# A change to a kernel

A Trainium2 kernel in Tile for eight cores. Each change is traced through the code before it is run; then its result is given, and at the end why.

## The inputs

From the reference program:

~~~python
D_MODEL = 1024
BATCH = 1
SEQ = 512
DEPTH = 2
GRID_W = 64
CTX_LEN = 256
MIX_W = D_MODEL
N_MIXERS = 4
GROUP_W = MIX_W // N_MIXERS
HEAD_DIM = 64
A_HEADS = GROUP_W // HEAD_DIM
A_KV_HEADS = A_HEADS // 2
A_WINDOW = 128
A_BLOCK = 128
B_CHUNK = 128
B_GROUPS = 4
B_GROUP_W = GROUP_W // B_GROUPS
C_POOLS = (2, 4, 8, 16)
C_GROUP_W = GROUP_W // len(C_POOLS)
D_HEADS = GROUP_W // HEAD_DIM
D_WIN_ROWS = 8
D_WIN_COLS = 16
FF_DIM = ((8 * D_MODEL + 3 * 256 - 1) // (3 * 256)) * 256
ROPE_BASE = 10000.0
NORM_EPS = 1e-6
NEG_INF = -1e30
IN_WIDTHS = (A_HEADS * HEAD_DIM, A_KV_HEADS * HEAD_DIM, A_KV_HEADS * HEAD_DIM,
             GROUP_W, GROUP_W,
             GROUP_W,
             D_HEADS * HEAD_DIM, D_HEADS * HEAD_DIM, D_HEADS * HEAD_DIM)
IN_TOTAL = sum(IN_WIDTHS)
kernel_name = "hymba_style_hybrid_dit_block"
_drawn_inputs = setup_float32
def setup_float32(seed: int = 0) -> dict:
    key = jax.random.key(0)
    ks = jax.random.split(key, 24)
    f32 = jnp.float32
    def nrm(k, shape, s):
        return jax.random.normal(k, shape, f32) * s
    D, L = D_MODEL, DEPTH
    return {
        "x": nrm(ks[0], (BATCH, SEQ, D), 1.0),
        "c": nrm(ks[1], (BATCH, D), 1.0),
        "ctx": nrm(ks[2], (BATCH, CTX_LEN, D), 1.0),
        "c_ctx": nrm(ks[3], (D,), 1.0),
        "w_mod": nrm(ks[4], (L, D, 6 * D), 0.5 * D ** -0.5),
        "b_mod": nrm(ks[5], (L, 6 * D), 0.02),
        "g_mix": 1.0 + nrm(ks[6], (L, D), 0.05),
        "g_ffn": 1.0 + nrm(ks[7], (L, D), 0.05),
        "w_in": nrm(ks[8], (L, D, IN_TOTAL), D ** -0.5),
        "w_out": nrm(ks[9], (L, MIX_W, D), MIX_W ** -0.5),
        "a_q_gain": 1.0 + nrm(ks[10], (L, HEAD_DIM), 0.05),
        "a_k_gain": 1.0 + nrm(ks[11], (L, HEAD_DIM), 0.05),
        "a_sink": nrm(ks[12], (L, A_HEADS), 0.5),
        "b_v_gain": 1.0 + nrm(ks[13], (L, GROUP_W), 0.05),
        "b_w_s": nrm(ks[14], (L, B_GROUPS, B_CHUNK, B_CHUNK), B_CHUNK ** -0.5),
        "b_b_s": 1.0 + nrm(ks[15], (L, B_GROUPS, B_CHUNK), 0.02),
        "c_w_pool": nrm(ks[16], (L, len(C_POOLS), C_GROUP_W, C_GROUP_W), C_GROUP_W ** -0.5),
        "c_scale": 1.0 + nrm(ks[17], (L, GROUP_W), 0.1),
        "d_q_gain": 1.0 + nrm(ks[18], (L, HEAD_DIM), 0.05),
        "d_k_gain": 1.0 + nrm(ks[19], (L, HEAD_DIM), 0.05),
        "d_rpb": nrm(ks[20], (L, D_HEADS, 2 * D_WIN_ROWS - 1, 2 * D_WIN_COLS - 1), 0.1),
        "w_gate": nrm(ks[21], (L, D, FF_DIM), D ** -0.5),
        "w_up": nrm(ks[22], (L, D, FF_DIM), D ** -0.5),
        "w_down": nrm(ks[23], (L, FF_DIM, D), FF_DIM ** -0.5),
    }
def setup_float32(seed=0):
    import zlib
    import numpy as np
    out = dict(_drawn_inputs(seed))
    spreads = {}
    factors = {'ctx': 2.943,
     'g_mix': 3.296,
     'g_ffn': 2.693,
     'a_q_gain': 8.0,
     'a_k_gain': 8.0,
     'a_sink': 8.0,
     'b_v_gain': 7.296,
     'b_b_s': 8.0,
     'c_scale': 3.061,
     'd_q_gain': 8.0,
     'd_k_gain': 8.0,
     'd_rpb': 39.765}
    for name, (base, spread) in spreads.items():
        noise = np.random.default_rng([zlib.crc32(name.encode()), seed]).standard_normal(out[name].shape)
        drawn = base * np.exp(spread * noise) if base else spread * noise
        out[name] = __import__('jax').numpy.asarray(drawn.astype(out[name].dtype))
    for name, factor in factors.items():
        out[name] = (out[name] * factor).astype(out[name].dtype)
    return out
def setup_inputs():
    return {k: jnp.asarray(v).astype(jnp.bfloat16) for k, v in setup_float32(0).items()}
~~~

## The kernel

This version passes the check below. Parts that the changes do not touch are left out, as marked.

~~~python
import numpy as np
import concourse.bass as bass
from concourse import mybir
BF = mybir.dt.bfloat16
F32 = mybir.dt.float32
AF = mybir.ActivationFunctionType
OP = mybir.AluOpType
AXL = mybir.AxisListType
AX = ("core_a", "core_b", "hbm")
GRP = [list(range(8))]
NEG = -1e30
def input_shard_spec():
# ... lines 13 to 25 left out
def _tables():
# ... lines 27 to 45 left out
    for d in range(128):
        dd = d % 64
# ... lines 48 to 55 left out
    add = np.zeros((2, 128, 896))
    add[0] = np.where(np.abs(j[None, :] - 384 - p[:, None]) <= 128, 0.0, NEG)
# ... lines 58 to 62 left out
    add[1] = np.where(ok, 0.0, NEG)
# ... lines 64 to 76 left out
    pc = np.zeros((8, 128, 8), np.float32)
# ... lines 78 to 86 left out
def kernel(tc, ins, outs):
    nc = tc.nc
    T = {k: nc.inline_tensor(v, name="tab_" + k) for k, v in _tables().items()}
    from contextlib import ExitStack
    with ExitStack() as es:
        W = es.enter_context(tc.sbuf_pool(name="W", bufs=1))
        A = es.enter_context(tc.sbuf_pool(name="A", bufs=1))
        A2 = es.enter_context(tc.sbuf_pool(name="A2", bufs=2))
        PB = es.enter_context(tc.psum_pool(name="PB", bufs=2))
        PP = es.enter_context(tc.psum_pool(name="PP", bufs=2))
        PC = es.enter_context(tc.psum_pool(name="PC", bufs=2))
        dram = es.enter_context(tc.tile_pool(name="dram", bufs=1, space=bass.MemoryType.DRAM))
        def big():
            return PB.tile([128, 1024], F32, name="S")
        def sp(dt=F32):
            return PP.tile([128, 512 if dt == F32 else 1024], dt, name="pt")
        def sc(dt=F32):
            return PC.tile([128, 512 if dt == F32 else 1024], dt, name="bc")
        def exch(pairs, mode, stream=None, after=()):
            with ExitStack() as st:
                for t in after:
                    st.enter_context(tc.issue_after(t.ins))
                with tc.collective(replica_groups=GRP, shared_outs=[o for o, _, _ in pairs], sems=len(pairs), stream=stream) as cc:
# ... lines 110 to 115 left out
        gate = [None]
        def ld(out, in_, eng=None):
            d = (eng or nc.sync).dma_start(out=out, in_=in_)
            if gate[0] is not None:
                tc.add_manual_dep(d.ins, gate[0].ins.name, SYNC, reason="bulk load behind the exchange")
            return d
        pidS = nc.sync.partition_id()
        pidT = nc.tensor.partition_id()
        pidG = nc.gpsimd.partition_id()
        typ = pidS // 4
# ... lines 126 to 128 left out
        wm0 = W.tile([128, 6144], BF, name="wm0", tag="wm")
        nc.sync.dma_start(out=wm0[:, 0:2048], in_=ins["w_mod"][0, :, 0:2048])
        cst = W.tile([128, 896], BF, name="cst")
        nc.scalar.dma_start(out=cst[:], in_=T["cst"][:, :])
        ident, ones, oblk, flip, rot = [cst[:, i * 128:(i + 1) * 128] for i in range(5)]
        sel = cst[0:4, 640:896].rearrange("p (a b) -> p a b", a=2)
        xsh = W.tile([96, 1024], BF, name="xsh")
# ... lines 136 to 144 stand in the diff
        band = W.tile([128, 4, 96], BF, name="band")
        msk = W.tile([128, 2, 896], BF, name="msk")
        mulT, addT = msk[:, 0, :], msk[:, 1, :]
        vec2r = W.tile([16, 128], BF, name="vec2r")
        wqkv = [W.tile([128, 8, 192], BF, name=f"wqkv{l}") for l in range(2)]
        wbc = {}
        wo = {}
# ... lines 152 to 165 left out
        def load_qkv(l):
            wi = ins["w_in"][l].rearrange("(k p) f -> p k f", p=128)
            ld(wqkv[l][:, :, 0:64], wi[:, :, bass.ds(qoff, 64)])
            ld(wqkv[l][:, :, 64:128], wi[:, :, bass.ds(koff, 64)])
            ld(wqkv[l][:, :, 128:192], wi[:, :, bass.ds(voff, 64)])
        def load_uv(l):
            wbc[l] = W.tile([128, 8, 768], BF, name=f"wbc{l}", tag="wbc")
# ... lines 173 to 179 left out
        def load_rT(l, eng):
            for r2 in range(2):
                o = l * 2048 + (1 - r2) * 128
                src = scr[o:o + 1]
                src = bass.AP(tensor=src.tensor, offset=src.offset, ap=[[1, 64], [128, 14], [1, 64]])
# ... lines 185 to 195 left out
        def load_out(l):
            wo[l] = W.tile([128, 8, 1024], BF, name=f"wo{l}", tag="wo")
            w = ins["w_out"][l]
            ld(wo[l][:, 4:8, :], w[256:768, :].rearrange("(k p) n -> p k n", p=128))
            for half, base in ((0, 0), (1, 768)):
                v = w[base:base + 256, :].rearrange("(R j p) n -> j R p n", R=4, j=4)
                for j in range(4):
                    ld(wo[l][half * 64:(half + 1) * 64, j, :], v[j])
        def load_gu(l):
            ld(wg[l][:], ins["w_gate"][l].rearrange("(k p) f -> p k f", p=128))
            ld(wu[l][:], ins["w_up"][l].rearrange("(k p) f -> p k f", p=128))
        def load_dn(l):
            ld(wd[l][:, 0:2, :], ins["w_down"][l][0:256].rearrange("(k p) f -> p k f", p=128))
# ... lines 209 to 224 stand in the diff
        es.enter_context(tc.manual_schedule(engines={ENG.PE, ENG.Activation, ENG.DVE, ENG.SP}))
        one1 = W.tile([128, 64], BF, name="one1")
        nc.vector.memset(one1[:], 1.0)
        epst = W.tile([128, 1], F32, name="epst")
        nc.vector.memset(epst[:], 1e-6)
        act = nc.scalar.activation
        V = nc.vector
        mm = nc.tensor.matmul
        def lnexp():
            return nc.scalar.preload_act_table_set("natural_log_exp_and_others")
        HS = [slice(0, 4), slice(4, 8)]
        last = [None]
        def send(pairs, mode, stream=None):
            last[0] = exch(pairs, mode, stream, after=[last[0]] if last[0] is not None else ())
# ... lines 239 to 249 stand in the diff
            return mg, send([(mg[:], mp[:], "R p f -> S p R f")], "repeat", stream="m")
        def mod_finish(l, mg, s0, s1):
            n = (s1 - s0) * 8
            md = mod[l][:, s0:s1].rearrange("p s k v -> p (s k v)")
            V.tensor_reduce(md, mg[:].rearrange("p r f -> p f r"), AXL.X, OP.add)
            mv = mod[l][:, s0:s1].rearrange("p s k v -> p (s k) v")
# ... lines 256 to 262 left out
        def bc(l, s, v, n, h):
            return mod[l][:, s, 4 * h:4 * h + 4, v].unsqueeze(2).to_broadcast([128, 4, n])
        class Norm:
            def __init__(self, l, xt, n, s_sh, s_sc, tag, pads=False, early=False):
                self.l, self.xt, self.n, self.s_sh, self.s_sc, self.tag, self.pads, self.early = l, xt, n, s_sh, s_sc, tag, pads, early
                self.v = 0 if n == 64 else 1
                self.a = A.tile([128, 8, n], F32, name=f"na{self.v}")
                self.sq = A.tile([128, 8, n], BF, name=f"sq{self.v}")
                self.r = A2.tile([128, n], F32, name=f"r{self.v}")
                self.hT = A.tile([128, 8, n], BF, name=f"hT{tag}")
            def half(self, h):
                ks = HS[h]
                act(self.sq[:, ks], self.xt[:, ks], AF.Square)
                if not self.early:
                    e = nc.gpsimd if self.v == 0 else nc.vector
                    e.tensor_tensor(self.a[:, ks], self.xt[:, ks], bc(self.l, self.s_sc, self.v, self.n, h), OP.mult)
            def sums(self):
                ps = sc() if self.n == 64 else sp()
                for k in range(8):
                    mm(ps[:, 0:self.n], ones, self.sq[:, k, :], start=k == 0, stop=k == 7)
                act(self.r[:], ps[:, 0:self.n], AF.Ln, bias=epst[:])
                act(self.r[:], self.r[:], AF.Exp, scale=-0.5)
            def rb(self):
# ... lines 286 to 289 left out
            def fin(self):
                n, v = self.n, self.v
                H = [A.tile([128, 4, 16 + 8 * n], BF, name=f"H{self.tag}{h}") for h in range(2)]
                prs = []
# ... lines 294 to 301 left out
                tr = send(prs, "repeat", stream="c" if v else None)
                return self.hT, H, tr
        vec2 = W.tile([128, 16], F32, name="vec2")
        def prep_gain(l, d):
# ... lines 306 to 314 left out
        def prep_bias(l, d):
# ... lines 316 to 321 left out
            TT = W.tile([128, 896], BF, name=f"TT{l}")
# ... lines 323 to 325 left out
        def prep_bc(l, d):
            wsT = W.tile([128, 4, 96], BF, name=f"wsT{l}")
            tp = sc(BF)
# ... lines 329 to 332 left out
            ps = sc()
            for gp in range(2):
                mm(ps[:, gp * 96:(gp + 1) * 96], sel[:, gp, :], bsr[l][:], start=True, stop=True)
            V.tensor_copy(bsb[:].rearrange("p g t -> p (g t)"), ps[:, 0:192])
            d.update(wsT=wsT, bsb=bsb)
        class QK:
            def __init__(self, l, H, n, pr, tag):
# ... lines 340 to 346 stand in the diff
                self.k = A.tile([64, Tn], BF, name=f"kT{tag}")
                if n == 64:
# ... lines 349 to 355 stand in the diff
            def square(self, i):
                c = slice(256 * i, 256 * i + 256)
                act(self.sq[:, c], self.p(i), AF.Square)
                if self.n == 64:
                    nc.scalar.copy(self.qn[:, c], self.p(i))
# ... lines 361 to 368 stand in the diff
                act(self.sd[:, c], ss[:, 256:512], AF.Ln, bias=epst[:])
                act(self.sd[:, c], self.sd[:, c], AF.Exp, scale=-0.5)
            def rope(self, i):
                c = slice(256 * i, 256 * i + 256)
                t2 = A2.tile([128, 256], F32, name="t2")
                V.tensor_tensor(t2[:], self.ss[i][:, 0:256], sinT[:, c], OP.mult)
                V.tensor_tensor(self.t1[:, c], self.t1[:, c], t2[:], OP.add)
            def fin(self, i):
                c = slice(256 * i, 256 * i + 256)
                if self.n == 64:
                    V.tensor_tensor(self.k[:, c], self.t1[64:128, c], self.sd[64:128, c], OP.mult)
                    V.tensor_tensor(self.q[:, c], self.t1[0:64, c], self.sd[0:64, c], OP.mult)
                else:
                    gq = self.pr["gq"]
                    V.scalar_tensor_tensor(self.k[:, c], self.p(i)[64:128], gq[64:128], self.sd[64:128, c], OP.mult, OP.mult)
                    V.scalar_tensor_tensor(self.q[:, c], self.p(i)[0:64], gq[0:64], self.sd[0:64, c], OP.mult, OP.mult)
        def v_proj(l, H, n, tag, pool=None):
            nt = 8 * n // 128
            ps = (pool or sp)()
            for t in range(nt):
                for k in range(8):
                    mm(ps[:, t * 64:(t + 1) * 64], H[k // 4][:, k % 4, 8 + 128 * t:136 + 128 * t],
                       wqkv[l][:, k, 128:192], start=k == 0, stop=k == 7)
            v = A.tile([128, nt, 64], BF, name=f"v{tag}")
            V.tensor_copy(v[:].rearrange("p a b -> p (a b)"), ps[:, 0:nt * 64])
            return v
        class Att:
            def __init__(self, pr, q, kts, vts, TT, asrc, n):
                self.pr, self.q, self.kts, self.vts, self.TT, self.asrc, self.n = pr, q, kts, vts, TT, asrc, n
                self.nk = sum(w for _, w in kts)
                self.S_, self.st, self.P, self.pt, self.PT, self.D, self.rb = {}, {}, {}, {}, {}, {}, {}
            def S(self, i, js=None):
                if i not in self.S_:
                    self.S_[i] = big()
                S = self.S_[i]
                o = 0
                for j, (kT, w) in enumerate(self.kts):
                    if js is None or j in js:
                        hasb = self.TT is not None and j == 0
                        if hasb:
                            b0 = 384 - 128 * i
                            mm(S[:, o:o + w], flip, self.TT[:, b0:b0 + w], start=True, stop=False)
# ... lines 411 to 414 left out
            def sm(self, i):
                S, nk = self.S_[i], self.nk
                st = self.st[i] = A2.tile([128, 4], F32, name="st")
                V.tensor_reduce(st[:, 0:1], S[:, 0:nk + 1], AXL.X, OP.max, negate=True)
                P = self.P[i] = A2.tile([128, nk + 1], BF, name=f"P{self.n}")
                act(P[:], S[:, 0:nk + 1], AF.Exp, bias=st[:, 0:1], accum_out=st[:, 1:2])
            def T(self, i):
                nk = self.nk
                nkt = nk // 128
                st, S = self.st[i], self.S_[i]
                V.reciprocal(st[:, 2:3], st[:, 1:2])
                D = A2.tile([128, 128], BF, name="D")
                V.tensor_scalar_mul(D[:], ident, st[:, 2:3])
                pt = sp(BF)
                PT = self.PT[i] = A2.tile([128, nkt, 128], BF, name=f"PT{self.n}")
                hk = nkt // 2
                P = self.P[i]
                for kt in range(nkt):
                    nc.tensor.transpose(pt[:, kt * 128:(kt + 1) * 128], P[:, kt * 128:(kt + 1) * 128], ident)
                mm(S[0:64, 896:1024], one1[:], D[:], start=True, stop=True)
                pv = pt[:, 0:nk].rearrange("p (a b) -> p a b", b=128)
                V.tensor_copy(PT[:, 0:hk], pv[:, 0:hk])
                rb = self.rb[i] = A2.tile([64, 128], F32, name="rb")
                nc.scalar.copy(rb[:], S[0:64, 896:1024])
                nc.scalar.copy(PT[:, hk:nkt], pv[:, hk:nkt])
            def pv(self, i):
                nd = 128 // self.n
                ps = sp()
                for kt, (v, vi) in enumerate(self.vts):
                    mm(ps[0:64, 0:128], v[:, vi, :], self.PT[i][:, kt, :], start=kt == 0, stop=kt == len(self.vts) - 1)
                V.tensor_tensor(self.asrc[:, i * nd:(i + 1) * nd, :], ps[0:64, 0:128].rearrange("p (s t) -> p s t", s=nd),
                                self.rb[i][:].rearrange("p (s t) -> p s t", s=nd), OP.mult)
            def send(self, tag):
                att = A.tile([128, 4, self.n], BF, name=f"att{tag}", tag=f"att{self.n}")
                tr = send([(att[:], self.asrc[:], "R (j p) S t -> S (R p) j t")], "rearrange", stream="c" if self.n == 32 else None)
                return att, tr
        class Mix:
            def __init__(self, l, pr, streams):
                self.l, self.pr, self.streams = l, pr, streams
                self.Wd = sum(n for _, _, n in streams)
                self.offs = [sum(n for _, _, n in streams[:j]) for j in range(len(streams))]
                self.gv = A.tile([128, 2, 256], F32, name="gv")
# ... lines 457 to 462 stand in the diff
                o = self.offs[j]
                dv = 2 if n == 64 else 4
                for k in range(8):
                    mm(self.vps[:, j * 256:j * 256 + 256], H[k // 4][:, k % 4, bass.ds((pidT // dv) * 128 + 8, 128)],
                       wbc[l][:, k, 256:512], start=k == 0, stop=k == 7)
                for m in range(2):
                    for k in range(8):
                        mm(self.ups[:, m * 96 + o:m * 96 + o + n], wbc[l][:, k, m * 128:(m + 1) * 128], hT[:, k, :], start=k == 0, stop=k == 7)
            def gelu(self):
                ns, Wd = len(self.streams), self.Wd
# ... lines 473 to 489 stand in the diff
                for j in range(len(self.streams)):
                    bs = A.tile([128, 6], F32, name=f"bst{j}")
                    V.bn_stats(bs[:], self.gv[:, j])
                    mv = A.tile([128, 4], F32, name=f"bmv{j}")
                    V.bn_aggr(mv[:, 0:2], bs[:])
# ... lines 495 to 498 left out
            def vhat(self):
                for j, mv in enumerate(self.mvs):
                    vh = A.tile([128, 256], BF, name=f"vh{j}")
                    V.tensor_scalar(vh[:], self.gv[:, j], mv[:, 0:1], mv[:, 3:4], OP.subtract, OP.mult)
                    self.vh.append(vh)
# ... lines 504 to 510 stand in the diff
                pT = A.tile([128, 2, 96], BF, name="pT")
                V.tensor_copy(pT[:, :, 0:Wd], pps[:, 0:192].rearrange("p (m t) -> p m t", m=2)[:, :, 0:Wd])
                self.pT = pT
            def z(self):
                l, Wd = self.l, self.Wd
# ... lines 516 to 524 left out
                mb = self.mb = A.tile([128, 4, 96], BF, name=f"mb{l}", tag="mb")
# ... lines 526 to 528 left out
                for gp in range(2):
                    V.scalar_tensor_tensor(zt[:, gp, 0:Wd], zv[:, gp, 0:Wd], vec2[:, 6 + 2 * l + gp:7 + 2 * l + gp],
                                           self.pr["bsb"][:, gp, 0:Wd], OP.mult, OP.add)
                V.tensor_tensor(mb[:, 0:2, 0:Wd], zt[:, :, 0:Wd], self.u[:, :, 0:Wd], OP.mult)
        class Out:
            def __init__(self, l, mb, o, xt, n, tag):
                self.l, self.mb, self.o, self.xt, self.n = l, mb, o, xt, n
                self.v = 0 if n == 64 else 1
                self.x1 = A.tile([128, 8, n], F32, name=f"x1{tag}", tag=f"x1{n}")
                self.ps = [(sp() if n == 64 else sc())[:, 0:4 * n].rearrange("p (d t) -> p d t", d=4) for _ in range(2)]
            def mbpart(self):
                for h in range(2):
                    for d in range(4):
                        dt = 4 * h + d
                        for kk in range(4, 8):
                            mm(self.ps[h][:, d], wo[self.l][:, kk, dt * 128:(dt + 1) * 128], self.mb[:, kk - 4, self.o:self.o + self.n],
                               start=kk == 4 and d == 0, stop=False, skip_group_check=True)
            def attpart(self, att, h):
                for d in range(4):
                    dt = 4 * h + d
                    for kk in range(4):
                        mm(self.ps[h][:, d], wo[self.l][:, kk, dt * 128:(dt + 1) * 128], att[:, kk, :], start=False, stop=kk == 3, skip_group_check=True)
                ks = HS[h]
# ... lines 552 to 572 stand in the diff
                    mm(self.ps[f][0:M, o:o + self.Tn], wt[:, k, f * 128:f * 128 + M], self.H[k // 4][:, k % 4, 8:8 + self.Tn], start=k == 0, stop=k == 7)
            def silu(self, f):
                M = 128 if f < 2 else 96
                ps, Tn = self.ps[f], self.Tn
                if self.n == 64:
# ... lines 578 to 584 left out
                act(t[0:M], t[0:M], AF.Ln, bias=1.0)
                act(t[0:M], t[0:M], AF.Exp, scale=-1.0)
            def gate(self, f):
                M = 128 if f < 2 else 96
                ps, Tn, t = self.ps[f], self.Tn, self.t[f]
# ... lines 590 to 620 stand in the diff
        tp = sc(BF)
        for k in range(8):
            nc.tensor.transpose(tp[:, k * 96:(k + 1) * 96], xsh[:, k * 128:(k + 1) * 128], ident[0:96, 0:96])
        tv = tp[:, 0:768].rearrange("p (k t) -> p k t", k=8)
        V.tensor_copy(xT[:], tv[:, :, 0:64])
        V.tensor_copy(xTc[:], tv[:, :, 64:96])
        nx = Norm(0, xT, 64, 0, 1, "x", True, True)
# ... lines 628 to 634 left out
        tp = sc(BF)
        nc.tensor.transpose(tp[:, 0:128], vecr[:], ident)
        vec = W.tile([128, 128], F32, name="vec")
        V.tensor_copy(vec[:], tp[:, 0:128])
        nx.pre()
        ncx.pre()
# ... lines 641 to 649 stand in the diff
        ld(band[:].rearrange("p a b -> p (a b)"), T["band"][bass.ds(pidS, 1)].rearrange("o p g f -> (o p) (g f)"))
        load_out(0)
        load_gu(0)
        load_rT(1, nc.sync)
        tp = sc(BF)
# ... lines 655 to 672 stand in the diff
        qc.proj(0)
        qc.square(0)
        qc.sums(0)
# ... lines 676 to 744 stand in the diff
            ncx.half(h)
# ... lines 746 to 864 stand in the diff
~~~

## The check

Each version is built for the chip and then run in the instruction-level simulator with its race detector on. The run must end, and the outputs must be finite and agree with the reference within bounds. A version can fail by a data race, a semaphore race, a deadlock, NaN or inf, wrong values, a read of memory that it has not written, or a refusal by the build. The simulator fills memory that was never written with NaN and refuses most reads of bytes that still belong to an earlier tile. Tile gives a tile its slot at its first write; tiles of one tag take their slots in the order in which the code first writes them, while other ready work may be reordered; a deadlock over slots is found when the kernel is built.

## Change 1, to the kernel above

~~~diff
--- before.py
+++ after.py
@@ -136,9 +136,6 @@
         nc.scalar.dma_start(out=xsh[0:64, :], in_=ins["x"][0])
         nc.scalar.dma_start(out=xsh[64:96, :], in_=ins["ctx"][0])
         vecr = W.tile([128, 128], BF, name="vecr")
-        nc.sync.dma_start(out=vecr[0:96, :], in_=ins["b_mod"].rearrange("l (k p) -> (l k) p", p=128))
-        nc.sync.dma_start(out=vecr[96:112, :], in_=ins["g_mix"].rearrange("l (k p) -> (l k) p", p=128))
-        nc.sync.dma_start(out=vecr[112:128, :], in_=ins["g_ffn"].rearrange("l (k p) -> (l k) p", p=128))
         cs2 = W.tile([128, 2, 512], F32, name="cs2")
         cosT, sinT = cs2[:, 0, :], cs2[:, 1, :]
         pct = W.tile([128, 8], F32, name="pct")
@@ -209,16 +206,17 @@
             ld(wd[l][0:96, 2, :], ins["w_down"][l][256:352])
         load_rpb()
         ld(cs2[:].rearrange("p a b -> p (a b)"), T["cs"][bass.ds(typ, 1)].rearrange("o p f -> (o p) f"))
-        load_qkv(0)
-        ld(pct[:], T["pc"][bass.ds(pidS, 1)].rearrange("o p f -> (o p) f"))
+        ld(vecr[0:96, :], ins["b_mod"].rearrange("l (k p) -> (l k) p", p=128))
+        ld(vecr[96:112, :], ins["g_mix"].rearrange("l (k p) -> (l k) p", p=128))
+        ld(vecr[112:128, :], ins["g_ffn"].rearrange("l (k p) -> (l k) p", p=128))
         nc.vector.memset(vec2r[:], 0.0)
         ld(vec2r[10:12, 0:64], ins["a_q_gain"][:, :])
         ld(vec2r[10:12, 64:128], ins["a_k_gain"][:, :])
         ld(vec2r[12:14, 0:64], ins["d_q_gain"][:, :])
         ld(vec2r[12:14, 64:128], ins["d_k_gain"][:, :])
-        ld(msk[:].rearrange("p a b -> p (a b)"), T["msk"][bass.ds(typ, 1)].rearrange("o p f -> (o p) f"))
         ld(vec2r[2:6, :], ins["c_scale"].rearrange("l (k p) -> (l k) p", p=128))
         ld(vec2r[6:10, :], ins["b_v_gain"].rearrange("l (k p) -> (l k) p", p=128))
+        ld(pct[:], T["pc"][bass.ds(pidS, 1)].rearrange("o p f -> (o p) f"))
         sk_ap = ins["a_sink"][:, :]
         ld(skr[:], bass.AP(tensor=sk_ap.tensor, offset=sk_ap.offset, ap=[[0, 128], [4, 2], [1, 4]]))
         ENG = mybir.EngineType
@@ -239,11 +237,16 @@
             return last[0]
         mod = [W.tile([128, 6, 8, 2], F32, name=f"mod{l}") for l in range(2)]
         def modulation(l, wm, s0, s1):
+            return mod_send(l, mod_mm(wm, s0, s1), s0, s1)
+        def mod_mm(wm, s0, s1):
             n = (s1 - s0) * 8
             ps = sc()
             for i in range(n):
                 m = s0 * 8 + i
                 mm(ps[:, 2 * i:2 * i + 2], wm[:, m * 128:(m + 1) * 128], cs[:], start=True, stop=True)
+            return ps
+        def mod_send(l, ps, s0, s1):
+            n = (s1 - s0) * 8
             mp = A.tile([128, 2 * n], F32, name=f"mp{l}{s0}", tag="mp")
             V.tensor_copy(mp[:], ps[:, 0:2 * n])
             mg = A.tile([128, 8, 2 * n], F32, name=f"mg{l}{s0}", tag="mg")
@@ -340,7 +343,7 @@
                 self.l, self.H, self.n, self.pr = l, H, n, pr
                 self.ss = {}
                 Tn = 8 * n
-                self.ps = big() if n == 64 else sp()
+                self.ps = [big(), big()] if n == 64 else [sp()]
                 self.sq = A.tile([128, Tn], BF, name=f"qsq{n}")
                 self.sd = A.tile([128, Tn], F32, name=f"qsd{n}")
                 self.q = A.tile([64, Tn], BF, name=f"qT{tag}")
@@ -349,7 +352,7 @@
                     self.qn = A.tile([128, Tn], BF, name="qn")
                     self.t1 = A.tile([128, Tn], F32, name="t1")
             def p(self, i):
-                return self.ps[:, 512 * i:512 * i + 256]
+                return self.ps[i][:, 0:256]
             def proj(self, i):
                 for k in range(8):
                     mm(self.p(i), wqkv[self.l][:, k, 0:128], self.H[k // 4][:, k % 4, 8 + 256 * i:264 + 256 * i], start=k == 0, stop=k == 7)
@@ -361,8 +364,7 @@
                     V.scalar_tensor_tensor(self.t1[:, c], self.p(i), self.pr["gq"][:], cosT[:, c], OP.mult, OP.mult)
             def sums(self, i):
                 c = slice(256 * i, 256 * i + 256)
-                ss = sp() if self.n == 64 else self.ps
-                self.ss[i] = ss
+                ss = self.ss[i] = sp() if self.n == 64 else self.ps[i]
                 mm(ss[:, 256:512], oblk, self.sq[:, c], start=True, stop=True)
                 if self.n == 64:
                     mm(ss[:, 0:256], self.pr["rg"][:], self.qn[:, c], start=True, stop=True)
@@ -457,6 +459,7 @@
                 self.u = A.tile([128, 2, 96], F32, name="u")
                 self.vps = sc()
                 self.ups = sc()
+                self.cps, self.cins = {}, {}
             def uv(self, j):
                 l = self.l
                 hT, H, n = self.streams[j]
@@ -473,17 +476,17 @@
                 act(self.gv[:, 0:ns], self.vps[:].rearrange("p (a b) -> p a b", a=2)[:, 0:ns], AF.Gelu_apprx_tanh)
                 act(self.u[:, :, 0:Wd], self.ups[:, 0:192].rearrange("p (m t) -> p m t", m=2)[:, :, 0:Wd], AF.Gelu_apprx_tanh)
                 lnexp()
-            def c(self):
+            def c(self, j):
+                hT, H, n = self.streams[j]
+                w = n + 16
                 cps = sc()
-                self.cins = []
-                for j, (hT, H, n) in enumerate(self.streams):
-                    w = n + 16
-                    for k in range(8):
-                        mm(cps[0:w, j * 256:j * 256 + 256], H[k // 4][:, k % 4, bass.ds(pidT * n, w)], wbc[self.l][:, k, 512:768],
-                           start=k == 0, stop=k == 7)
-                    cin = A.tile([w, 256], BF, name=f"cin{n}")
-                    V.tensor_copy(cin[:], cps[0:w, j * 256:j * 256 + 256])
-                    self.cins.append(cin)
+                for k in range(8):
+                    mm(cps[0:w, 0:256], H[k // 4][:, k % 4, bass.ds(pidT * n, w)], wbc[self.l][:, k, 512:768], start=k == 0, stop=k == 7)
+                self.cps[j] = cps
+            def cin(self, j):
+                w = self.streams[j][2] + 16
+                cin = self.cins[j] = A.tile([w, 256], BF, name=f"cin{w - 16}")
+                V.tensor_copy(cin[:], self.cps[j][0:w, 0:256])
             def ln(self):
                 self.vh = []
                 mvs = []
@@ -504,7 +507,8 @@
             def pool(self):
                 l, Wd = self.l, self.Wd
                 pps = sc()
-                for (hT, H, n), o, cin in zip(self.streams, self.offs, self.cins):
+                for j, ((hT, H, n), o) in enumerate(zip(self.streams, self.offs)):
+                    cin = self.cins[j]
                     for g in range(4):
                         mm(pps[(g % 2) * 64:(g % 2) * 64 + 64, (g // 2) * 96 + o:(g // 2) * 96 + o + n],
                            cin[:, g * 64:(g + 1) * 64], band[0:n + 16, g, o:o + n], start=True, stop=True)
@@ -552,21 +556,22 @@
                 V.tensor_tensor(self.x1[:, ks], self.ps[h], bc(self.l, 2, self.v, self.n, h), OP.mult)
                 V.tensor_tensor(self.x1[:, ks], self.x1[:, ks], self.xt[:, ks], OP.add)
         class FFN:
-            def __init__(self, l, H, n, xt):
+            def __init__(self, l, H, n, xt, chunks=None):
                 self.l, self.H, self.n, self.xt = l, H, n, xt
                 self.v = 0 if n == 64 else 1
                 self.Tn = 8 * n
                 self.av = A.tile([128, 3, self.Tn], BF, name=f"act{n}")
                 self.x2 = A.tile([128, 8, n], F32, name="x2x" if n == 64 else "x2c")
-                self.nch = 2 if n == 64 else 1
-                self.dc = 8 // self.nch
+                self.chunks = chunks or [[0, 1, 2, 3], [4, 5, 6, 7]]
                 self.dst = []
                 self.ps = {}
                 self.t = {}
-            def up(self, f, w):
+            def up(self, f, w, nwarm=0):
                 M = 128 if f < 2 else 96
                 if w == 0:
-                    self.ps[f] = big() if self.n == 64 else (sp() if f else sc())
+                    self.ps[f] = big() if self.n == 64 else (big() if f else sc())
+                    if nwarm:
+                        warm(self.ps[f], nwarm)
                 o = w * self.Tn
                 wt = (wg, wu)[w][self.l]
                 for k in range(8):
@@ -590,31 +595,39 @@
                 V.tensor_tensor(t[0:M], ps[0:M, 0:Tn], t[0:M], OP.mult)
                 V.tensor_tensor(self.av[0:M, f, :], ps[0:M, Tn:2 * Tn], t[0:M], OP.mult)
             def down(self, c, d):
+                ch = self.chunks[c]
                 if d == 0:
-                    self.src = A.tile([128, 8, self.dc, self.n], BF, name=f"ds{self.n}{c}")
-                dt = c * self.dc + d
+                    self.src = A.tile([128, 8, len(ch), self.n], BF, name=f"ds{self.n}{c}", tag=f"ds{self.n}{c}" if c < 2 else "ds320")
+                dt = ch[d]
                 ps = sp() if self.n == 64 or d % 2 else sc()
                 for f in range(3):
                     M = 128 if f < 2 else 96
                     mm(ps[:, 0:self.Tn], wd[self.l][0:M, f, dt * 128:(dt + 1) * 128], self.av[0:M, f, :], start=f == 0, stop=f == 2)
                 (V.tensor_copy if d % 2 else nc.scalar.copy)(self.src[:, :, d, :], ps[:, 0:self.Tn].rearrange("p (s t) -> p s t", s=8))
             def a2a(self, c):
-                dst = A.tile([128, 8, self.dc, self.n], BF, name=f"dd{self.n}{c}")
+                dst = A.tile([128, 8, len(self.chunks[c]), self.n], BF, name=f"dd{self.n}{c}", tag=f"dd{self.n}{c}" if c < 2 else "dd320")
                 self.dst.append(dst)
-                return send([(dst[:], self.src[:], "R p S d t -> S p R d t")], "rearrange", stream="c" if self.n == 32 else None)
+                return send([(dst[:], self.src[:], "R p S d t -> S p R d t")], "rearrange",
+                            stream="c" if self.n == 32 else (None, "b", "d")[c])
             def reduce(self, c):
-                dc, n, x2 = self.dc, self.n, self.x2
+                ch = self.chunks[c]
+                n, x2, dc = self.n, self.x2, len(ch)
                 ps = big()
                 for r in range(8):
                     mm(ps[:, 0:dc * n], ident, self.dst[c][:, r].rearrange("p d t -> p (d t)"), start=r == 0, stop=r == 7)
-                for h in ([c] if self.nch == 2 else [0, 1]):
-                    p = ps[:, (h * 4 - c * dc) * n:(h * 4 - c * dc + 4) * n].rearrange("p (d t) -> p d t", d=4)
-                    V.tensor_tensor(x2[:, HS[h]], p, bc(self.l, 5, self.v, n, h), OP.mult)
-                    V.tensor_tensor(x2[:, HS[h]], x2[:, HS[h]], self.xt[:, HS[h]], OP.add)
+                for o in range(0, dc, 4):
+                    ks = slice(ch[o], ch[o] + min(4, dc))
+                    m = ks.stop - ks.start
+                    g = mod[self.l][:, 5, ks, self.v].unsqueeze(2).to_broadcast([128, m, n])
+                    V.tensor_tensor(x2[:, ks], ps[:, o * n:(o + m) * n].rearrange("p (d t) -> p d t", d=m), g, OP.mult)
+                    V.tensor_tensor(x2[:, ks], x2[:, ks], self.xt[:, ks], OP.add)
+        def warm(ps, n):
+            for _ in range(n):
+                mm(ps[:, 0:512], ident, cst[:, 0:512], start=True, stop=True)
         cs = W.tile([128, 2], BF, name="cs")
         act(cs[:], c2[:], AF.Silu)
         lnexp()
-        mg, tr = modulation(0, wm0, 0, 2)
+        mg, trm = modulation(0, wm0, 0, 2)
         load_rT(0, nc.gpsimd)
         xT = A.tile([128, 8, 64], F32, name="xT0")
         xTc = A.tile([128, 8, 32], F32, name="xT0c")
@@ -641,9 +654,11 @@
         mod_finish(0, mg, 0, 2)
         hTx, Hx, trx = nx.fin()
         hTc, Hc, trc = ncx.fin()
-        gate[0] = tr
+        gate[0] = trm
+        load_qkv(0)
+        gate[0] = trc
         load_uv(0)
-        gate[0] = trc
+        ld(msk[:].rearrange("p a b -> p (a b)"), T["msk"][bass.ds(typ, 1)].rearrange("o p f -> (o p) f"))
         load_c(0)
         ld(wm0[:, 2048:6144], ins["w_mod"][0, :, 2048:6144])
         load_small(0)
@@ -655,18 +670,44 @@
         nc.tensor.transpose(tp[:, 0:16], vec2r[:], ident[0:16, 0:16])
         V.tensor_copy(vec2[:], tp[:, 0:16])
         prs = [dict(), dict()]
+        prep_gain(0, prs[0])
+        prep_gain(1, prs[1])
+        nop = lambda: None
+        def qkv_x(l, Hx, pr, nwarm):
+            qx = QK(l, Hx, 64, pr, "x")
+            warm(qx.ps[0], nwarm)
+            for i in range(2):
+                qx.proj(i)
+                qx.square(i)
+            for i in range(2):
+                qx.sums(i)
+            if l == 0:
+                prep_bias(0, pr)
+            for i in range(2):
+                qx.rope(i)
+                qx.fin(i)
+            return qx
+        def attention(at, f):
+            at.sm(0)
+            at.sm(1)
+            f[0]()
+            at.T(0)
+            at.T(1)
+            f[1]()
+            at.S(2)
+            at.sm(2)
+            at.pv(0)
+            at.S(3)
+            at.sm(3)
+            at.pv(1)
+            f[2]()
+            at.T(2)
+            at.T(3)
+            f[3]()
+            at.pv(2)
+            at.pv(3)
         pr = prs[0]
-        prep_gain(0, pr)
-        prep_bias(0, pr)
-        qx = QK(0, Hx, 64, pr, "x")
-        for i in range(2):
-            qx.proj(i)
-            qx.square(i)
-        for i in range(2):
-            qx.sums(i)
-        for i in range(2):
-            qx.rope(i)
-            qx.fin(i)
+        qx = qkv_x(0, Hx, pr, 10)
         mx = Mix(0, pr, [(hTx, Hx, 64), (hTc, Hc, 32)])
         mx.uv(0)
         qc = QK(0, Hc, 32, pr, "c")
@@ -676,69 +717,57 @@
         qc.fin(0)
         mx.uv(1)
         mx.gelu()
+        asrc = A.tile([64, 8, 64], BF, name="asrc")
+        asrcc = A.tile([64, 8, 32], BF, name="asrcc")
+        at = Att(pr, qx.q, [(qx.k, 512), (qc.k, 256)], None, pr["TT"], asrc, 64)
+        for i in range(2):
+            at.S(i)
         vx = v_proj(0, Hx, 64, "x")
         vc = v_proj(0, Hc, 32, "c")
         vcl = [(vc, i) for i in range(2)]
-        asrc = A.tile([64, 8, 64], BF, name="asrc")
-        asrcc = A.tile([64, 8, 32], BF, name="asrcc")
-        at = Att(pr, qx.q, [(qx.k, 512), (qc.k, 256)], [(vx, i) for i in range(4)] + vcl, pr["TT"], asrc, 64)
+        at.vts = [(vx, i) for i in range(4)] + vcl
         atc = Att(pr, qc.q, [(qc.k, 256)], vcl, None, asrcc, 32)
-        def attention(at, f, first=True):
-            if first:
-                at.S(0)
-                at.S(1)
-            at.sm(0)
-            at.sm(1)
-            f[0]()
-            at.T(0)
-            at.T(1)
-            at.S(2)
-            at.pv(0)
-            at.S(3)
-            f[1]()
-            at.pv(1)
-            at.sm(2)
-            at.sm(3)
-            f[2]()
-            at.T(2)
-            at.T(3)
-            at.pv(2)
-            at.pv(3)
-        def f0():
-            mx.c()
+        later = []
         def f1():
+            later.append(modulation(0, wm0, 2, 6)[0])
+        def f2():
+            mx.c(1)
+            mx.cin(0)
+            mx.cin(1)
+            prep_bc(0, pr)
             mx.ln()
-            prep_bc(0, pr)
-        def f2():
-            global_mod.append(modulation(0, wm0, 2, 6))
-            mx.vhat()
-            mx.pool()
-        global_mod = []
-        attention(at, [f0, f1, f2])
-        att, tr = at.send("x0")
-        gate[0] = tr
+        attention(at, [lambda: mx.c(0), f1, f2, mx.vhat])
+        att, tra = at.send("x0")
+        wm1 = W.tile([128, 6144], BF, name="wm1", tag="wm")
+        for h in range(3):
+            ld(wm1[:, h * 2048:(h + 1) * 2048], ins["w_mod"][1, :, h * 2048:(h + 1) * 2048])
+        gate[0] = tra
         load_dn(0)
+        mx.pool()
         mx.z()
         atc.S(0)
         atc.S(1)
+        ox = Out(0, mx.mb, 0, xT, 64, "x0")
+        ox.mbpart()
+        mod_finish(0, later[0], 2, 6)
         atc.sm(0)
         atc.sm(1)
         atc.T(0)
         atc.T(1)
+        nx = Norm(0, ox.x1, 64, 3, 4, "x")
+        ox.attpart(att, 0)
+        nx.half(0)
         atc.pv(0)
         atc.pv(1)
         attc, _ = atc.send("c0")
-        ox = Out(0, mx.mb, 0, xT, 64, "x0")
-        ox.mbpart()
-        mod_finish(0, global_mod[0][0], 2, 6)
-        nx = Norm(0, ox.x1, 64, 3, 4, "x")
-        for h in range(2):
-            ox.attpart(att, h)
-            nx.half(h)
+        ox.attpart(att, 1)
+        nx.half(1)
         nx.sums()
+        mps = mod_mm(wm1, 0, 6)
+        _, H2x, trx = nx.fin()
+        mg1, _ = mod_send(1, mps, 0, 6)
         oc = Out(0, mx.mb, 64, xTc, 32, "c0")
         oc.mbpart()
-        _, H2x, trx = nx.fin()
         ncx = Norm(0, oc.x1, 32, 3, 4, "c")
         for h in range(2):
             oc.attpart(attc, h)
@@ -746,119 +775,100 @@
         ncx.sums()
         _, H2c, trc = ncx.fin()
         gate[0] = trc
-        wm1 = W.tile([128, 6144], BF, name="wm1", tag="wm")
-        for h in range(3):
-            ld(wm1[:, h * 2048:(h + 1) * 2048], ins["w_mod"][1, :, h * 2048:(h + 1) * 2048])
         load_qkv(1)
         load_uv(1)
         load_small(1)
-        def ffn_x(F, after_up):
+        fx = FFN(0, H2x, 64, ox.x1)
+        fc = FFN(0, H2c, 32, oc.x1, [list(range(8))])
+        def up_x(fx, nwarm):
             for f in range(3):
-                F.up(f, 0)
-                F.up(f, 1)
-                F.silu(f)
+                for w in range(2):
+                    fx.up(f, w, nwarm if f + w == 0 else 0)
+                fx.silu(f)
             lnexp()
-            after_up()
-            for c in range(2):
-                for d in range(4):
+        def down(F):
+            for c, ch in enumerate(F.chunks):
+                for d in range(len(ch)):
                     F.down(c, d)
                 F.a2a(c)
-        fx = FFN(0, H2x, 64, ox.x1)
-        fc = FFN(0, H2c, 32, oc.x1)
-        pr = prs[1]
-        def mod1():
-            global_mod.append(modulation(1, wm1, 0, 6))
-        ffn_x(fx, mod1)
-        prep_gain(1, pr)
-        prep_bias(1, pr)
+        up_x(fx, 3)
+        mod_finish(1, mg1, 0, 6)
+        prep_bias(1, prs[1])
+        for f in range(3):
+            for w in range(2):
+                fc.up(f, w)
+            fc.silu(f)
+            fc.gate(f)
+        down(fx)
+        for d in range(4):
+            fc.down(0, d)
         nx = Norm(1, fx.x2, 64, 0, 1, "x", True)
-        fc.up(0, 0)
-        fc.silu(0)
-        fc.up(0, 1)
-        mod_finish(1, global_mod[1][0], 0, 6)
-        fc.gate(0)
         fx.reduce(0)
         nx.half(0)
-        fc.up(1, 0)
-        fc.silu(1)
+        for d in range(4, 8):
+            fc.down(0, d)
+        fc.a2a(0)
         fx.reduce(1)
         nx.half(1)
-        fc.up(1, 1)
         nx.sums()
         hTx, Hx, trx = nx.fin()
         gate[0] = trx
         load_c(1)
         load_out(1)
         load_gu(1)
-        fc.up(2, 0)
-        fc.gate(1)
-        fc.silu(2)
-        fc.up(2, 1)
-        fc.gate(2)
-        for d in range(8):
-            fc.down(0, d)
-        fc.a2a(0)
-        qx = QK(1, Hx, 64, pr, "x")
-        for i in range(2):
-            qx.proj(i)
-            qx.square(i)
-        for i in range(2):
-            qx.sums(i)
-        for i in range(2):
-            qx.rope(i)
-            qx.fin(i)
-        mx = Mix(1, pr, [(hTx, Hx, 64)])
-        mx.uv(0)
         fc.reduce(0)
         ncx = Norm(1, fc.x2, 32, 0, 1, "c")
         ncx.half(0)
         ncx.half(1)
-        vx = v_proj(1, Hx, 64, "x")
         ncx.sums()
         hTc, Hc, trc = ncx.fin()
-        mx.gelu()
-        mx.c()
-        prep_bc(1, pr)
-        mx.ln()
-        mx.vhat()
-        mx.pool()
-        mx.z()
+        pr = prs[1]
+        qx = qkv_x(1, Hx, pr, 4)
+        mx = Mix(1, pr, [(hTx, Hx, 64)])
+        mx.uv(0)
         qc = QK(1, Hc, 32, pr, "c")
-        at = Att(pr, qx.q, [(qx.k, 512), (qc.k, 256)], None, pr["TT"], asrc, 64)
-        at.S(0, [0])
-        at.S(1, [0])
         qc.proj(0)
         qc.square(0)
         qc.sums(0)
         qc.fin(0)
+        mx.gelu()
+        at = Att(pr, qx.q, [(qx.k, 512), (qc.k, 256)], None, pr["TT"], asrc, 64)
+        for i in range(2):
+            at.S(i)
+        vx = v_proj(1, Hx, 64, "x")
         vc = v_proj(1, Hc, 32, "c")
         at.vts = [(vx, i) for i in range(4)] + [(vc, i) for i in range(2)]
-        at.S(0, [1])
-        at.S(1, [1])
-        nop = lambda: None
-        attention(at, [nop] * 3, first=False)
+        def f2():
+            mx.cin(0)
+            prep_bc(1, pr)
+            mx.ln()
+        attention(at, [lambda: mx.c(0), nop, f2, mx.vhat])
+        att, tra = at.send("x1")
+        gate[0] = tra
+        load_dn(1)
+        mx.pool()
+        mx.z()
         ox = Out(1, mx.mb, 0, fx.x2, 64, "x1")
         ox.mbpart()
-        att, tr = at.send("x1")
-        gate[0] = tr
-        load_dn(1)
         nx = Norm(1, ox.x1, 64, 3, 4, "x")
         for h in range(2):
             ox.attpart(att, h)
             nx.half(h)
         nx.sums()
         _, H2x, trx = nx.fin()
-        fx = FFN(1, H2x, 64, ox.x1)
-        ffn_x(fx, nop)
-        for c in range(2):
+        fx = FFN(1, H2x, 64, ox.x1, [[0, 1, 2, 3], [4, 5], [6, 7]])
+        up_x(fx, 9)
+        down(fx)
+        for c, ch in enumerate(fx.chunks):
             fx.reduce(c)
-            xb = A2.tile([128, 4, 64], BF, name="xb")
-            V.tensor_copy(xb[:], fx.x2[:, 4 * c:4 * c + 4])
+            w = len(ch)
+            xb = A2.tile([128, w, 64], BF, name="xb")
+            V.tensor_copy(xb[:], fx.x2[:, ch[0]:ch[0] + w])
             tp = sc(BF)
-            for k in range(4):
+            for k in range(w):
                 nc.tensor.transpose(tp[0:64, k * 128:(k + 1) * 128], xb[:, k, :], ident)
-            osrc = A2.tile([64, 512], BF, name="osrc")
-            V.tensor_copy(osrc[:], tp[0:64, 0:512])
-            og = W.tile([64, 8, 512], BF, name=f"og{c}", tag=("wm", "wbc")[c])
-            send([(og[:], osrc[:], "R p f -> S p R f")], "repeat", stream="o")
-            nc.sync.dma_start(out=outs[0][0].rearrange("(r t) d -> t r d", r=8)[:, :, c * 512:(c + 1) * 512], in_=og[:])
+            osrc = A2.tile([64, 128 * w], BF, name="osrc")
+            V.tensor_copy(osrc[:], tp[0:64, 0:128 * w])
+            og = W.tile([64, 8, 128 * w], BF, name=f"og{c}", tag=("wm", "wbc", "wo")[c])
+            send([(og[:], osrc[:], "R p f -> S p R f")], "repeat", stream=("o", "p", "q")[c])
+            nc.sync.dma_start(out=outs[0][0].rearrange("(r t) d -> t r d", r=8)[:, :, ch[0] * 128:(ch[0] + w) * 128], in_=og[:])
~~~

### Trace

1. Hunks in order.
- `vecr` loads move behind `load_rpb`; `load_qkv(0)` and the `msk` load move later, behind gates; `pct` moves within the SP stream.
- `modulation` splits into `mod_mm` (an `sc()` tile, tag "bc") and `mod_send` (tags "mp", "mg").
- `QK.ps` becomes a list: two `big()` tiles (tag "S") or one `sp()` (tag "pt"); `p(i)` indexes it.
- `Mix.c` splits into `c(j)` (one "bc" tile per stream) and `cin(j)`; `pool` reads `self.cins[j]`.
- `FFN` takes `chunks`; tags "ds320"/"dd320" serve a third chunk; streams "b" and "d" are added; `fc.up` uses `big()` for f>0; `warm` matmuls are added.
- Layer 0: `qkv_x`, a new `attention` order, `wm1` loaded early, and `ox.mbpart()` moved ahead of `atc.sm`/`atc.T`/`atc.pv`.
- Layer 1: a new order of `qkv_x`, and three output chunks with `og` under "wm", "wbc", "wo".

2. Moved loads. `vecr` is loaded by `ld` while `gate[0]` is still None, ahead of the transpose `tp[:, 0:128], vecr[:]`. All 128 rows are still written: 0:96, 96:112, 112:128. `msk` is written before the first `prep_bias` in code order, and its gate `trc` comes from `ncx.fin()`, already issued. `load_qkv(0)` waits on `trm`, which `modulation` returns as its second element. These reads have a writer under the same name.

3. `mod_mm`/`mod_send`. For (0,6), n = 48, so columns 0:96 of a 512-column tile are written and `mp` reads `2 * n` = 96. The body of `mod_finish` keeps the same sizes. `mg10` follows the `mod_finish(0, later[0], 2, 6)` that reads `mg02`, so the single "mg" slot is free in code order.

4. `QK`. Can two `big()` tiles stall the scores? "S" has two slots of [128,1024] F32, 4096 bytes or two banks each; 2·2 + 2 + 2 = 8 banks, the PSUM total the Trainium skill's PSUM page gives. `qx.ps[0]` and `qx.ps[1]` are last read in `square` for n = 64, since `rope` reads `self.ss[i]` and `fin` reads `t1` and `sd`. `at.S(0)` comes later, so both slots are free. `warm(qx.ps[0], 10)` writes columns 0:512, one bank, and `proj` restarts with `start=k == 0`. That overwrites, as the same page says of a matmul that clears the bits first.

5. `prep_bias(0, pr)` now sits between `qx.sums` and `qx.rope`, while `ss[0]` and `ss[1]` hold both "pt" slots. Would it need a third? Its body at lines 316 to 325 is mostly left out, so this stays open. The names inside `prep_gain`, now called for both layers early, are also left out.

6. `attention` on layer 0, PE order: c(0), T(0), T(1), modulation, S(2), pv(0), S(3), pv(1), f2, T(2), T(3), pv(2), pv(3).
- "pt": T(0) and T(1) take both slots. pv(0) takes the slot of T(0)'s `pt` after the DVE and ACT copies into `PT`, which T(0) itself issues.
- "S": S(2) waits for `rb` to be copied out of S(0), also issued in T(0).
- `P`, `st`, `D`, `PT` and `rb` have two slots each, and index 2 is first written after index 0's last read.
- "bc": `c(0)` holds one slot until `cin(0)` in f2. The modulation tile takes the other and is freed by the copy into `mp`; `c(1)` reuses that. Then `cin(0)` and `cin(1)` free both before `prep_bc`.
No cycle in this part.

7. The section after `att.send("x0")`. Code order is:
`atc.S(0)`, `atc.S(1)`, `ox = Out(0, mx.mb, 0, xT, 64, "x0")`, `ox.mbpart()`, `mod_finish`, `atc.sm(0)`, `atc.sm(1)`, `atc.T(0)`, `atc.T(1)`, `nx = Norm(...)`, `ox.attpart(att, 0)`, `nx.half(0)`, `atc.pv(0)`, `atc.pv(1)`, `atc.send`, `ox.attpart(att, 1)`.
`Out` for n = 64 allocates `(sp() if n == 64 else sc())` twice. `PP` is `tc.psum_pool(name="PP", bufs=2)` and every `sp()` has `name="pt"`, so the tag has exactly two slots. `mbpart` loops h = 0, 1 and writes `self.ps[h][:, d]` with `start=kk == 4 and d == 0`. On its return both "pt" slots belong to `ox.ps[0]` and `ox.ps[1]`.

8. Who frees them? `ox.ps[0]` still needs the matmuls of `attpart(att, 0)` and then `V.tensor_tensor(self.x1[:, ks], self.ps[h], ...)`; `ox.ps[1]` needs `attpart(att, 1)`. `mbpart` is not the last access to either tile, so no release can come earlier.

9. Who asks next? `atc.T(0)` does `pt = sp(BF)` and then transposes into `pt`. With nk = 256 and nkt = 2, both transposes write this third "pt" tile. Its first write needs a slot, and the oldest holder is `ox.ps[0]`. PE is in `tc.manual_schedule(engines={ENG.PE, ...})`, which fixes code order, so the PE stream stands at the transpose of `atc.T(0)`. The matmuls of `attpart(att, 0)` come after it on the same queue. The transpose waits for `ox.ps[0]`, whose release waits for matmuls behind the transpose: a cycle.

10. Could any escape hold? A bf16 `sp` tile has the same tag and bank size (1024 × 2 = 2048 bytes), so there is no separate slot for it. Could `ox` take `sc()`? Only for n = 32. In the old order `atc.T`, `atc.pv` and `atc.send` all preceded `ox = Out`, so `ox` took "pt" slots already freed by `pv`. The new order lacks that. Even past T(0), T(1) would wait for `ox.ps[1]`, and `atc.pv(0)`, also an `sp()`, precedes `attpart(att, 1)`. The suspicion follows through to a deadlock over slots.

11. Remaining places. `Out` for `oc` uses "bc" and comes after `mod_send` has copied `mps`. In layer 1 `ox.mbpart()` is followed directly by `attpart`, with no `sp()` in between in the printed lines.
FFN chunks: `[4, 5]` gives `ks` 4:6 and m = 2, with ps columns 0:128. The fc chunk gives 8·32 = 256 columns in two halves. "ds320" holds 8·8·32·2 = 4096 bytes and the third chunk needs 8·2·64·2 = 2048, so it fits. `og2` needs 8·256·2 = 4096 bytes per partition inside the `wo` slot of 16384. Stream names "b", "d", "p" and "q" go into `exch`, whose body is left out.

12. Weighing. The unseen bodies of `prep_bias`, `prep_gain` and `exch` leave only possible faults. The "pt" cycle of steps 7 to 9 rests on printed lines and holds on any schedule that keeps PE in code order. Since a slot deadlock is found when the kernel is built, it would be met before any value is computed. The forecast is a deadlock at `atc.T(0)` in layer 0, between its transposes and `ox.attpart(att, 0)`.

Verdict before the run: it deadlocks (chance of passing: 4 in 100).

### Result

The version deadlocked.

~~~text
concourse.bass_interp.DeadlockException: Deadlock detected!
Tile pt_962 (needed by I-964, InstMatmult from kernel.py::435) is waiting for a slot of tag 'pt' (without tag= or offset=, a tile's tag is its name) of pool 'PP' (bufs=2); all of that tag's slots are held by pt_914, pt_915.
Tile Hx0_1526 (needed by I-1530, InstMemset from kernel.py::302) is waiting for a slot of tag 'Hx0' (without tag= or offset=, a tile's tag is its name) of pool 'A' (bufs=1); all of that tag's slots are held by Hx0_1100.
Tile Hx1_1527 (needed by I-1534, InstMemset from kernel.py::302) is waiting for a slot of tag 'Hx1' (without tag= or offset=, a tile's tag is its name) of pool 'A' (bufs=1); all of that tag's slots are held by Hx1_1101.
If the tiles on a line above must be live at the same time, raise bufs= for their tag or give some of them another tag.
Core 0, ins I-965, InstMatmult from kernel.py::435 deadlocked waiting for instruction I-964, InstMatmult from kernel.py::435 to start in instruction I-965
Core 0, ins I-966, InstMatmult from kernel.py::436 deadlocked waiting for instruction I-965, InstMatmult from kernel.py::435 to start in instruction I-966
Core 0, ins I-967, InstTensorCopy from kernel.py::438 deadlocked waiting for instruction I-965, InstMatmult from kernel.py::435 to complete in instruction I-967
Core 0, ins I-967, InstTensorCopy from kernel.py::438 deadlocked waiting for instruction I-964, InstMatmult from kernel.py::435 to complete in instruction I-967
Core 0, ins I-969, InstTensorCopy from kernel.py::440 deadlocked waiting for instruction I-966, InstMatmult from kernel.py::436 to complete in instruction I-969
Core 0, ins I-970, InstTensorCopy from kernel.py::441 deadlocked waiting for instruction I-965, InstMatmult from kernel.py::435 to complete in instruction I-970
Core 0, ins I-970, InstTensorCopy from kernel.py::441 deadlocked waiting for instruction I-967, InstTensorCopy from kernel.py::438 to complete in instruction I-970
[cut]
~~~

## Trying a fix

Steps 7 to 10 found this: `pt_914` and `pt_915` are the two tiles of `ox`, `pt_962` is that of `atc.T(0)`, needed by I-964. The `Hx0_1526` and `Hx1_1527` lines are likely its consequence. The context tiles need slots outside "pt".

~~~diff
--- before.py
+++ after.py
@@ -428,5 +428,5 @@
                 D = A2.tile([128, 128], BF, name="D")
                 V.tensor_scalar_mul(D[:], ident, st[:, 2:3])
-                pt = sp(BF)
+                pt = sp(BF) if self.n == 64 else sc(BF)
                 PT = self.PT[i] = A2.tile([128, nkt, 128], BF, name=f"PT{self.n}")
                 hk = nkt // 2
@@ -442,5 +442,5 @@
             def pv(self, i):
                 nd = 128 // self.n
-                ps = sp()
+                ps = sp() if self.n == 64 else sc()
                 for kt, (v, vi) in enumerate(self.vts):
                     mm(ps[0:64, 0:128], v[:, vi, :], self.PT[i][:, kt, :], start=kt == 0, stop=kt == len(self.vts) - 1)
~~~

The context attention now takes four "bc" tiles in turn; each is freed by copies or a multiply that need nothing from `ox`, and `pool` and `prep_bc` have finished with theirs. `nx.sums` follows them. PSUM stays at eight banks. The left-out lines of `z`, and the new streams and layer 1 order that the build never reached, are the remaining risk. Passing is likelier than not. Chance of passing: 72 in 100.

The patched version passed the check.

The run confirms that moving the context attention's tiles to "bc" cures the slot cycle with the early `ox.mbpart()` kept; it was not run on a chip. The Hx0 and Hx1 waits went with it. "The context tiles need slots outside "pt"" is too strong: moving `ox`, with both its `mbpart` and its `attpart` calls, after `atc.pv(1)` would also break the cycle, though it gives up the early `ox.mbpart()`. "need nothing from `ox`" fails in DVE code order, where `atc.pv(0)`'s multiply stands behind `ox`'s first read.

## Why change 1 failed

An engine held to code order by `tc.manual_schedule` cannot reach a matmul on which a slot's release depends while it waits for that slot. The rule comes from the printed `bufs=2`, from a tile taking its slot at its first write, and from PE standing in the engine list. Before the change `atc.T`, `atc.pv` and `atc.send` all preceded `Out`, so no `sp()` tile was first written while `ox` held both slots.

On a chip. The build stops while the instructions are being ordered, so no program exists and nothing reaches a chip.

The trace in hindsight. Steps 7 to 9 decided it, and the message confirms their "pt" cycle. No printed line shows step 9's "the oldest holder is `ox.ps[0]`" to be wrong; the message names both holders without an order.

Step 6 is incomplete: its "pt" account stops at `pv(0)`, while `pv(1)`, `T(2)`, `T(3)`, `pv(2)` and `pv(3)` also use "pt". Each of those waits only for DVE or ACT reads already issued, so its conclusion stands.

Step 10's "T(1) would wait for `ox.ps[1]`" does not follow. Had T(0) got a slot, its `pt` would be released by the copies that T(0) itself issues, and T(1) could take that slot. The forecast does not rest on this sentence.

Step 5 left `prep_bias` open on unprinted lines, and step 11's stream names rested on an unprinted body. The patched version keeps both and passes, so neither holds a fault that the check finds.

To carry over. When a reordering opens accumulators early and closes them late on an engine held to code order, count the slots of their tag against every tile of that tag first written in between.
